# A change to a kernel

A Trainium2 kernel in raw Bass. Each change is traced through the code before it is run; then its result is given, and at the end why.

## The inputs

From the reference program:

~~~python
D_MODEL = 1024
BATCH = 1
SEQ = 256
DEPTH = 2
RNN_WIDTH = D_MODEL // 2
RNN_BLOCKS = 8
RNN_BLOCK = RNN_WIDTH // RNN_BLOCKS
CONV_WIDTH = 4
RGLRU_C = 8.0
ATTN_HEADS = 4
ATTN_HEAD_DIM = 64
ATTN_V_DIM = 2 * ATTN_HEAD_DIM
QK_WIDTH = ATTN_HEADS * 2 * ATTN_HEAD_DIM
ATTN_WIDTH = ATTN_HEADS * ATTN_V_DIM
ROPE_THETA = 10000.0
Q_BLOCK = 128
NEG_INF = -1e30
SSM_WIDTH = D_MODEL // 2
SSM_GROUP = 16
SSM_GROUPS = SSM_WIDTH // SSM_GROUP
SSM_STATE = 64
N_BRANCH = 3
IN_SPLITS = (RNN_WIDTH, 2 * RNN_WIDTH, 2 * RNN_WIDTH + QK_WIDTH, 2 * RNN_WIDTH + 2 * QK_WIDTH, 2 * RNN_WIDTH + 2 * QK_WIDTH + ATTN_WIDTH, 2 * RNN_WIDTH + 2 * QK_WIDTH + ATTN_WIDTH + SSM_WIDTH)
IN_COLS = IN_SPLITS[-1] + N_BRANCH * D_MODEL
N_GROUPS = 4
EXPERTS_PER_GROUP = 8
TOP_K_FINE = 2
EXPERT_FF = D_MODEL // 2
kernel_name = 'hybrid_rglru_diffattn_s5_hmoe'
~~~

The reference program's inputs, by name, type and shape:

~~~text
x: float32 [1, 256, 1024]
positions: int32 [1, 256]
mix_norm_g: float32 [2, 1024]
w_in: float32 [2, 1024, 6144]
conv_w: float32 [2, 4, 512]
conv_b: float32 [2, 512]
rg_wa: float32 [2, 8, 64, 64]
rg_ba: float32 [2, 512]
rg_wx: float32 [2, 8, 64, 64]
rg_bx: float32 [2, 512]
rg_lambda: float32 [2, 512]
lam_q1: float32 [2, 64]
lam_k1: float32 [2, 64]
lam_q2: float32 [2, 64]
lam_k2: float32 [2, 64]
subln_g: float32 [2, 128]
ssm_lambda_re: float32 [2, 32, 64]
ssm_lambda_im: float32 [2, 32, 64]
ssm_b_re: float32 [2, 32, 64, 16]
ssm_b_im: float32 [2, 32, 64, 16]
ssm_c_re: float32 [2, 32, 16, 64]
ssm_c_im: float32 [2, 32, 16, 64]
ssm_d: float32 [2, 32, 16]
ssm_log_dt: float32 [2, 32]
ssm_glu_w: float32 [2, 512, 512]
ssm_glu_b: float32 [2, 512]
proj_rnn: float32 [2, 512, 1024]
proj_attn: float32 [2, 512, 1024]
proj_ssm: float32 [2, 512, 1024]
w_out: float32 [2, 1024, 1024]
ffn_norm_g: float32 [2, 1024]
router_coarse_w: float32 [2, 1024, 4]
router_coarse_b: float32 [2, 4]
router_fine_w: float32 [2, 1024, 32]
router_fine_b: float32 [2, 32]
expert_w1: float32 [2, 4, 8, 1024, 512]
expert_w3: float32 [2, 4, 8, 1024, 512]
expert_w2: float32 [2, 4, 8, 512, 1024]
final_norm_g: float32 [1024]
~~~

## The kernel

This version passes the check below. Parts that the changes do not touch are left out, as marked.

~~~python
from contextlib import ExitStack
import concourse.bass as bass
from concourse import mybir
F32 = mybir.dt.float32
I32 = mybir.dt.int32
ALU = mybir.AluOpType
ACT = mybir.ActivationFunctionType
AX = mybir.AxisListType.X
ds = bass.ds
P = 128
DEPTH = 2
D = 1024
KD = D // P
SEQ = 256
TT = SEQ // P
W = 512
KW = W // P
GATE0 = 6 * W
HEADS = 4
HD = 64
HALF = HD // 2
JT = 16
NS = 64
GI = 16
NEXP = 32
PAIRS = NEXP // 2
SLOTS = 64
FF = 512
MAX_PASSES = SEQ // SLOTS
UNITS = 6
PAIR_UNITS = 12
UNIT = 2048
MIX_UNITS = 36
MIX_FILLS = MIX_UNITS // UNITS
C_ID, C_TRI, C_MASK, C_I64, C_I32, C_FREQ, C_LINIT, C_ONEM, C_I32M = 0, 128, 256, 384, 448, 480, 512, 514, 516
C_COLS = 548
R_DT, R_RE, R_IM, R_MIXG, R_FFNG, R_CW, R_CB, R_BA, R_BX, R_LAM, R_D, R_GLUB, R_SUB = (
    0, 16, 32, 48, 56, 64, 80, 84, 88, 92, 96, 100, 104)
R_ROWS = 105
LATE = 7
EARLY = 4 * (12 - LATE) - 15
PROJ_UNIT, GLU_UNIT, OUT_UNIT = (24, 28, 30), 26, 32
PARAM_ROWS = (
# ... lines 44 to 46 left out
N_ROWS = 1 + len(PARAM_ROWS)
N_PARAMS = 32
A_SMALL = 52, 136
BU_BANK = (4, 6, 4, 6, 4, 4, 4, 4)
MAGIC = 12582912.0
INV_2PI = 0.15915494309189535
PI = 3.141592502593994
PI_2A, PI_2B, PI_2C = 6.28125, 0.0019350051879882812, 3.0199159819567e-07
def mixer_units():
    units = []
    for c in (0, 5, 2, 3, 1, 4):
        units += [("in", c * W, kh) for kh in range(2)]
    for c in range(6):
        units += [("in", GATE0 + c * W, kh) for kh in range(2)]
    units += [("proj", 0, h) for h in range(2)]
    units += [("glu", 0, 0), ("glu", 1, 0)]
    units += [("proj", b, h) for b in (1, 2) for h in range(2)]
    units += [("out", h, kh) for h in range(2) for kh in range(2)]
    assert len(units) == MIX_UNITS
    return units
def hybrid_kernel(nc, a, consts, out):
    ctx = ExitStack()
    with ctx:
        def sb(name, shape, dt=F32):
            return ctx.enter_context(nc.sbuf_tensor(name, shape, dt))
        def sem(name):
            return ctx.enter_context(nc.semaphore(name))
        ring = sb("ring", [P, UNITS, UNIT])
        cst = sb("cst", [P, C_COLS])
# ... lines 76 to 103 left out
        wa = sb("wa", [P, KW, P])
        wx = sb("wx", [P, KW, P])
        bnat = sb("bnat", [P, 2, JT, 2 * GI])
        bmat = sb("bmat", [P, 2, KW, P])
        cdup = sb("cdup", [P, 2, KW, P])
# ... lines 109 to 112 left out
        rsn = sb("rsn", [P, TT, HALF])
        notreset = sb("notreset", [P, SEQ])
        small = sb("small", [P, 160])
# ... lines 116 to 119 left out
        passes = sb("passes", [P, 1], I32)
        passes_f = sb("passes_f", [P, 1])
        ones = sb("ones", [P, P])
        pos_i = sb("pos_i", [P, TT], I32)
        isreset = sb("isreset", [P, SEQ])
        ps = ctx.enter_context(nc.psum_tensor("ps", [P, 8, 512], F32))
# ... lines 126 to 128 left out
        rms_row = sb("rms_row", [P, SEQ])
        ident = cst[:, C_ID:C_ID + P]
        xe = work[:, 0, :].rearrange("p (k s) -> p k s", k=KD)
        ye = work[:, 1, :]
# ... lines 133 to 137 left out
        weighted = attn_o[:, :, P:2 * P]
        ring_ready = [sem(f"ring_ready{i}") for i in range(PAIR_UNITS)]
        unit_used = [sem(f"unit_used{i}") for i in range(PAIR_UNITS)]
        rows_ready, params_ready = sem("rows_ready"), sem("params_ready")
        arena_free = sem("arena_free")
        rotor_base, rotor_ready, rotor_used = sem("rotor_base"), sem("rotor_ready"), sem("rotor_used")
        pool_step = sem("pool_step")
        paced = sem("paced")
        start_ready = sem("start_ready")
        zeroed = sem("zeroed")
        out_ready = sem("out_ready")
        stored = sem("stored")
        layer_sems = []
        def lsem(name):
            s = sem(name)
            layer_sems.append(s)
            return s
        arrive = sem("arrive")
        release_pe, release_act = sem("release_pe"), sem("release_act")
        dve_step, act_step = lsem("dve_step"), lsem("act_step")
        dve_moe_step, act_moe_step = sem("dve_moe_step"), sem("act_moe_step")
        param_cols, col_copied = lsem("param_cols"), lsem("col_copied")
        raw_dt = lsem("raw_dt")
        b_turned, b_copied = lsem("b_turned"), lsem("b_copied")
        c_turned, c_copied = lsem("c_turned"), lsem("c_copied")
# ... lines 163 to 188 left out
        gather_done, xe_out, onehot_ready, weighted_ready = (
            sem("gather_done"), sem("xe_out"), sem("onehot_ready"), sem("weighted_ready"))
        ye_out = sem("ye_out")
        scat_done, scat_read = sem("scat_done"), sem("scat_read")
        rank_moved, layer_out, final_g_ready = sem("rank_moved"), sem("layer_out"), sem("final_g_ready")
        angle_ready, sine_ready = sem("angle_ready"), sem("sine_ready")
        final_in, final_out = sem("final_in"), sem("final_out")
        units = mixer_units()
        def unit(u):
            v = ring[:, u, :] if u < UNITS else arena[:, u - UNITS, :]
            return v.rearrange("p (k n) -> p k n", n=W)
        def mixer_fill(i, l, p0):
            return l * MIX_FILLS + p0 * PAIRS + i // UNITS
        def pair_fill(u, l, g):
            return (l + 1) * MIX_FILLS + g if u < UNITS else g
        def used_in_mixer(eng, i, l, p0):
            eng.wait_ge(unit_used[i % UNITS], mixer_fill(i, l, p0) + 2)
        def used_in_pair(eng, u, l, g):
            eng.wait_ge(unit_used[u], pair_fill(u, l, g) + 2)
        def doubling(eng, tc, tsn, n, power, t0, t1, j0, nj):
            er = pre[:, j0:j0 + nj, power, 0].unsqueeze(2).to_broadcast([P, nj, n])
            ei = pre[:, j0:j0 + nj, power, 1].unsqueeze(2).to_broadcast([P, nj, n])
            c, s = tc[:, :, 0:n], tsn[:, :, 0:n]
            yield eng.tensor_tensor(t0, c, er, ALU.mult)
            yield eng.tensor_tensor(t1, s, ei, ALU.mult)
            yield eng.tensor_tensor(tc[:, :, n:2 * n], t0, t1, ALU.subtract)
            yield eng.tensor_tensor(t0, c, ei, ALU.mult)
            yield eng.tensor_tensor(t1, s, er, ALU.mult)
            yield eng.tensor_tensor(tsn[:, :, n:2 * n], t0, t1, ALU.add)
        rotors = ((tcos[:, :, :], tsin[:, :, :]), tuple(stage[:, t, :].rearrange("p (j s) -> p j s", s=SEQ) for t in range(2)))
        block = ctx.enter_context(nc.Block())
        @block.gpsimd
        def _(pool):
            with pool.Fori(0, DEPTH) as l:
                steps = [0]
                def after(ins):
                    steps[0] += 1
                    ins.then_inc(pool_step, 1)
                    pool.wait_ge(pool_step, steps[0])
                pool.wait_ge(rotor_base, l + 1)
                for k in range(1, 4):
                    if k >= 2:
                        pool.wait_ge(rotor_used, l * 2 + k - 1)
                    pool.sem_inc(paced, 1)
                    tc, tsn = rotors[k % 2]
                    after(pool.tensor_copy(tc[:, :, 0:32], bcos[:, 4 * k:4 * k + 4, :]))
                    after(pool.tensor_copy(tsn[:, :, 0:32], bsin[:, 4 * k:4 * k + 4, :]))
                    for n in (5, 6, 7):
                        nj = min(4, SEQ >> n)
                        for j in range(0, 4, nj):
                            t0, t1 = (rotor_tmp[:, r, 0:nj << n].rearrange("p (j n) -> p j n", j=nj) for r in range(2))
                            for ins in doubling(pool, tc[:, j:j + nj], tsn[:, j:j + nj], 1 << n, n, t0, t1, 4 * k + j, nj):
                                after(ins)
                    pool.sem_inc(rotor_ready, 1)
                pool.sem_clear(pool_step)
        @block.sync
        def _(sp):
            w_in = a["w_in"].rearrange("l (kh k p) n -> l kh p k n", kh=2, p=P)
            w_out = a["w_out"].rearrange("l (kh k p) n -> l kh p k n", kh=2, p=P)
            proj = [a[n].rearrange("l (k p) n -> l p k n", p=P) for n in ("proj_rnn", "proj_attn", "proj_ssm")]
            glu = a["ssm_glu_w"].rearrange("l (h k p) n -> l h p k n", h=2, p=P)
            w1 = a["expert_w1"].rearrange("l g e (kh k p) f -> (l g e) kh p k f", kh=2, p=P)
            w3 = a["expert_w3"].rearrange("l g e (kh k p) f -> (l g e) kh p k f", kh=2, p=P)
            w2 = a["expert_w2"].rearrange("l g e (k p) n -> (l g e) p k n", p=P)
            def one(ap, l):
                v = ap[ds(l, 1)]
                names = " ".join("bcdef"[:len(v.shape) - 1])
                return v.rearrange(f"a {names} -> (a {names.split()[0]}) {' '.join(names.split()[1:])}")
            sp.dma_start(cst[:, :], consts).then_inc(start_ready, 16)
            sp.dma_start(x[:, :, :], a["x"].rearrange("b (t p) d -> (b p) t d", p=P)).then_inc(start_ready, 16)
            with nc.allow_non_contiguous_dma(reason="one position per partition"):
                sp.dma_start(pos_i[:, :], a["positions"].rearrange("b (t p) -> (b p) t", p=P)).then_inc(start_ready, 16)
            sp.dma_start(notreset[:, :].bitcast(I32), a["positions"].to_broadcast([P, SEQ])).then_inc(start_ready, 16)
            sp.wait_ge(zeroed, 1)
            with sp.Fori(0, DEPTH) as l:
                p0 = sp.value_load(passes[0:1, 0:1], min_val=0, max_val=MAX_PASSES * DEPTH)
                loads = [0]
                def load(dst, src):
                    loads[0] += 1
                    sp.dma_start(dst, src).then_inc(params_ready, 16)
                def rows(r, name, n):
                    v = a[name][ds(l, 1)]
                    names = "b c d"[:2 * len(v.shape) - 3]
                    sp.dma_start(raw[r:r + n, :], v.rearrange(f"a {names} -> (a {names})").rearrange("(n p) -> n p", p=P))\
                      .then_inc(rows_ready, 16)
                def fill(u, before, src, hold=False):
                    sp.wait_ge(unit_used[u], before + 1)
                    if hold:
                        sp.sem_inc(paced, 1)
                    src = src.rearrange("a p k n -> (a p) k n")
                    sp.dma_start(unit(u)[:, 0:src.shape[1], :], src).then_inc(ring_ready[u], 16)
                def mixer_units_from(first, end):
                    for i in range(first, end):
                        name, b, c = units[i]
                        if name == "in":
                            src = w_in[ds(l, 1), c, :, :, b:b + W]
                        elif name == "proj":
                            src = proj[b][ds(l, 1), :, :, c * W:(c + 1) * W]
                        elif name == "glu":
                            src = glu[ds(l, 1), b]
                        else:
                            src = w_out[ds(l, 1), c, :, :, b * W:(b + 1) * W]
                        fill(i % UNITS, mixer_fill(i, l, p0), src, hold=(i == 0))
                with nc.allow_non_contiguous_dma(reason="small parameters"):
                    sp.dma_start(ldt[:, :], a["ssm_log_dt"][ds(l, 1)].rearrange("a (j h) -> (a j) h", h=2)).then_inc(rows_ready, 16)
                    for row in PARAM_ROWS:
                        rows(*row)
                mixer_units_from(0, UNITS)
                with nc.allow_non_contiguous_dma(reason="small parameters"):
                    for n, name in enumerate(("ssm_b_re", "ssm_b_im")):
                        b = a[name][ds(l, 1)].rearrange("a (j h) n i -> (a h) n j i", h=2)
                        for h in range(2):
                            load(bnat[NS * h:NS * h + NS, n, :, GI * h:GI * h + GI], b[h])
                    for n, name in enumerate(("ssm_c_re", "ssm_c_im")):
                        c = a[name][ds(l, 1)].rearrange("a (k j h) i n -> (a j) h i k n", k=KW, h=2)
                        for j in range(4):
                            for h in range(2):
                                r = 32 * j + GI * h
                                load(cdup[r:r + GI, n, :, NS * h:NS * h + NS], c[j, h])
                    for t, name in ((wa, "rg_wa"), (wx, "rg_wx")):
                        g = a[name][ds(l, 1)].rearrange("a (k h) i j -> (a h) i k j", h=2)
                        for h in range(2):
                            load(t[64 * h:64 * h + 64, :, 64 * h:64 * h + 64], g[h])
                    for n, name in enumerate(("lam_q1", "lam_k1", "lam_q2", "lam_k2")):
                        load(lamv[:, n, :], a[name][ds(l, 1)].to_broadcast([P, HD]))
                    load(rbias[:, 0:4], a["router_coarse_b"][ds(l, 1)].to_broadcast([P, 4]))
                    load(rbias[:, 4:36], a["router_fine_b"][ds(l, 1)].to_broadcast([P, NEXP]))
                    load(rw[:, :, 0:4], a["router_coarse_w"][ds(l, 1)].rearrange("a (k p) n -> (a p) k n", p=P))
# ... lines 317 to 319 left out
                def fill_pair(p, i):
                    g = p * PAIRS + i
                    u = 0
                    for w in (w1, w3):
                        for kh in range(2):
                            for e in range(2):
                                if u == UNITS:
                                    sp.wait_ge(arena_free, l + 1)
                                    sp.sem_inc(paced, 1)
                                fill(u, pair_fill(u, l, g), w[ds(l * NEXP + i * 2 + e, 1), kh])
                                u += 1
                    for h in range(2):
                        for e in range(2):
                            fill(u, pair_fill(u, l, g), w2[ds(l * NEXP + i * 2 + e, 1), :, :, h * W:(h + 1) * W])
                            u += 1
                with sp.Fori(0, PAIRS) as i:
                    fill_pair(p0, i)
                sp.wait_ge(passes_sp, 1)
                sp.sem_clear(passes_sp)
                p1 = sp.value_load(passes[0:1, 0:1], min_val=0, max_val=MAX_PASSES * DEPTH)
                with sp.If(p0 + 1 < p1):
                    with sp.Fori(p0 + 1, p1) as p:
                        with sp.Fori(0, PAIRS) as i:
                            fill_pair(p, i)
            sp.wait_ge(layer_out, DEPTH)
            sp.dma_start(final_g, a["final_norm_g"].to_broadcast([P, D])).then_inc(final_g_ready, 16)
            sp.wait_ge(out_ready, 1)
            sp.dma_start(out.rearrange("b (t p) d -> (b p) t d", p=P), stage[:, :, :]).then_inc(stored, 16)
            sp.wait_ge(stored, 16)
        @block.tensor
        def _(pe):
            for u in range(PAIR_UNITS):
                pe.nop().then_inc(unit_used[u], 1)
            pe.wait_ge(start_ready, 64)
            pe.wait_ge(zeroed, 1)
            with pe.Fori(0, DEPTH) as l:
                p0 = pe.value_load(passes[0:1, 0:1], min_val=0, max_val=MAX_PASSES * DEPTH)
                pe.nop().then_inc(arrive, 1)
                pe.wait_ge(release_pe, 1)
                pe.sem_clear(release_pe)
                def turn_x(k0, k1):
                    for k in range(k0, k1):
                        for t in range(TT):
                            mm = pe.transpose(ps[:, k // 2, (k % 2) * SEQ + t * P:(k % 2) * SEQ + (t + 1) * P],
                                              x[:, t, k * P:(k + 1) * P], ident)
                    return mm
                def spread_rms(n):
                    pe.wait_ge(diag_ready, n)
                    pe.matmul(ps[:, 4, 0:SEQ], ones[:, :], attn_w[:, :], start=True, stop=True).then_inc(row_done, 1)
                turn_x(0, KD).then_inc(x_turned, 1)
                pe.wait_ge(raw_dt, 1)
                pe.transpose(ps[:, 6, 0:R_ROWS], raw[0:R_ROWS, :], ident[0:R_ROWS, 0:R_ROWS]).then_inc(param_cols, 1)
                spread_rms(1)
                def turn_bc():
                    pe.wait_ge(params_ready, (l + 1) * (16 * N_PARAMS))
                    for n in range(2):
                        for k in range(KW):
                            v = bnat[:, n, 4 * k:4 * k + 4, :].rearrange("p j c -> p (j c)")
                            mm = pe.transpose(ps[:, 4 + n, k * P:(k + 1) * P], v, ident)
                    mm.then_inc(b_turned, 1)
                    pe.wait_ge(col_copied, 1)
                    for n in range(2):
                        for k in range(KW):
                            mm = pe.transpose(ps[:, 6 + n, k * P:(k + 1) * P], cdup[:, n, k, :], ident)
                    mm.then_inc(c_turned, 1)
                def unit_ready(i):
                    pe.wait_ge(ring_ready[i % UNITS], (mixer_fill(i, l, p0) + 1) * 16)
                def in_part(c, kh, t):
                    i = 2 * c + kh
                    if t == 0:
                        if kh == 0 and c >= 2:
                            pe.wait_ge(chunk_out, c - 1)
                        unit_ready(i)
                    for k in range(4):
                        kk = 4 * kh + k
                        mm = pe.matmul(ps[:, 2 * (c % 2) + t, :], xT[:, kk, t * P:(t + 1) * P], unit(i % UNITS)[:, k, :],
                                       start=(kk == 0), stop=(kk == KD - 1))
                    if t == TT - 1:
                        mm.then_inc(unit_used[i % UNITS], 1)
                def in_half(c, kh):
                    for t in range(TT):
                        in_part(c, kh, t)
                def weights_first(bank, wt, m, k, yT, kk, last):
                    return pe.matmul(ps[:, bank + m // 2, (m % 2) * SEQ:(m % 2 + 1) * SEQ], wt[:, k, m * P:(m + 1) * P],
                                     yT[:, kk, :], start=(kk == 0), stop=(kk == last))
                def tile_T(c, m, bank):
                    for k in range(KD):
                        i = 2 * c + k // 4
                        mm = weights_first(bank, unit(i % UNITS), m, k % 4, xT, k, KD - 1)
                        if m == KW - 1 and k % 4 == 3:
                            mm.then_inc(unit_used[i % UNITS], 1)
                    return mm
                def in_half_T(c, h):
                    if h == 0:
                        if c >= 2:
                            pe.wait_ge(chunk_out, c - 1)
                        unit_ready(2 * c)
                        unit_ready(2 * c + 1)
                    for m in (2 * h, 2 * h + 1):
                        tile_T(c, m, 2 * (c % 2))
# ... lines 420 to 433 left out
                def turn_chunk(n):
                    if n == 0:
                        pe.wait_ge(rope_ready, 1)
                        pe.wait_ge(bu_read, 2)
                    else:
                        pe.wait_ge(turn_copied, n)
                    for k in range(KW):
                        for t in range(TT):
                            mm = pe.transpose(ps[:, 6 + k // 2, (k % 2) * SEQ + t * P:(k % 2) * SEQ + (t + 1) * P],
                                              qkv[:, t, n * W + k * P:n * W + (k + 1) * P], ident)
                    mm.then_inc(turned, 1)
                def rgate(n, wt):
                    if n == 0:
                        pe.wait_ge(conv_ready, 1)
                        pe.wait_ge(b_copied, 1)
                    else:
                        pe.wait_ge(c_copied, 1)
                    for k in range(KW):
                        mm = pe.matmul(ps[:, 4 + 2 * n + k // 2, (k % 2) * SEQ:(k % 2 + 1) * SEQ], wt[:, k, :],
                                       work[:, 0, k * SEQ:(k + 1) * SEQ], start=True, stop=True)
                    mm.then_inc(rgate_done, 1)
                def scores(n):
                    h, t = divmod(n, TT)
                    if n == 0:
                        pe.wait_ge(turn_copied, 2)
                        pe.wait_ge(bu_read, 4)
                    else:
                        pe.wait_ge(prob_in, n)
                    for c in range(2):
                        mm = pe.matmul(ps[:, 6 + c, 0:(t + 1) * P], qT[64 * c:64 * c + 64, h, t * P:(t + 1) * P],
                                       kT[64 * c:64 * c + 64, h, 0:(t + 1) * P], start=True, stop=True)
                    mm.then_inc(score_done, 1)
                def turn_w(n):
                    h, t = divmod(n, TT)
                    if n == 0:
                        pe.wait_ge(chunk_out, LATE)
                    pe.wait_ge(w_ready, n + 1)
                    for k in range(t + 1):
                        mm = pe.transpose(ps[:, 2, k * P:(k + 1) * P], attn_w[:, k * P:(k + 1) * P], ident)
                    mm.then_inc(wT_done, 1)
                def attend(n):
                    h, t = divmod(n, TT)
                    pe.wait_ge(wT_out, n + 1)
                    if n >= 1:
                        pe.wait_ge(o_out, n)
                    for k in range(t + 1):
                        mm = pe.matmul(ps[:, 3, 0:P], attn_wT[:, k, :], qkv[:, k, 2 * W + h * P:2 * W + (h + 1) * P],
                                       start=(k == 0), stop=(k == t))
                    mm.then_inc(o_done, 1)
# ... lines 483 to 500 left out
                def cy(k):
                    pe.wait_ge(s_ready, k + 1)
                    for q in range(4):
                        j = 4 * k + q
                        for n, (cm, w) in enumerate(((0, 0), (1, 1), (2, 2), (2, 3))):
                            mm = pe.matmul(ps[32 * q:32 * q + 32, 4, 0:SEQ], ccoef[:, cm, j, :],
                                           work[:, w, q * SEQ:(q + 1) * SEQ], start=(n == 0), stop=(n == 3))
                    mm.then_inc(y_done, 1)
# ... lines 509 to 590 left out
                def out_half(h, kh):
                    i = OUT_UNIT + 2 * h + kh
                    pe.wait_ge(proj_read, 5 + kh)
                    unit_ready(i)
                    wt = unit(i % UNITS)
                    for t in range(TT):
                        for k in range(4):
                            kk = 4 * kh + k
                            mm = pe.matmul(ps[:, 2 * h + t, :], xT[:, kk, t * P:(t + 1) * P], wt[:, k, :],
                                           start=(kk == 0), stop=(kk == KD - 1))
                    mm.then_inc(unit_used[i % UNITS], 1)
                def logits(h):
                    pe.wait_ge(xT_ready, 2 + h)
                    for t in range(TT):
                        for k in range(4 * h, 4 * h + 4):
                            mm = pe.matmul(ps[:, 6 + t, 0:36], xT[:, k, t * P:(t + 1) * P], rw[:, k, :],
                                           start=(k == 0), stop=(k == KD - 1))
                    return mm
# ... lines 609 to 624 left out
                pe.matmul(ps[:, 7, 64:96], ones[:, :], sel[:, 0, :], start=True, stop=False)
                pe.matmul(ps[:, 7, 64:96], ones[:, :], sel[:, 1, :], start=False, stop=True).then_inc(cum_done, 1)
                def gather(ready):
                    pe.wait_ge(onehot_ready, ready)
                    pe.wait_ge(xe_out, ready)
                    for k in range(KD):
                        for t in range(TT):
                            mm = pe.matmul(ps[:, 4 + k // 4, (k % 4) * P:(k % 4 + 1) * P], stage[:, t, k * P:(k + 1) * P],
                                           onehot[:, t, :], start=(t == 0), stop=(t == TT - 1))
                    mm.then_inc(gather_done, 1)
                def scatter(g):
                    for n in range(2 * TT):
                        h, t = divmod(n, TT)
                        pe.wait_ge(scat_read, g * (2 * TT) + n + 1)
                        pe.matmul(ps[:, 7 - n % 2, :], pgT[:, t * P:(t + 1) * P], ye[:, h * W:(h + 1) * W],
                                  start=True, stop=True).then_inc(scat_done, 1)
                pe.wait_ge(xn_ready, 1)
                gather((l + 1) + p0 * PAIRS)
                pe.wait_ge(blank_pair, 1)
                pe.wait_ge(passes_pe, 1)
                pe.sem_clear(passes_pe)
                p1 = pe.value_load(passes[0:1, 0:1], min_val=0, max_val=MAX_PASSES * DEPTH)
                with pe.Fori(p0, p1) as p:
                    with pe.Fori(0, PAIRS) as i:
                        g = p * PAIRS + i
                        pe.wait_ge(xe_out, g + (l + 2))
                        u = 0
                        for n in range(2):
# ... lines 653 to 678 left out
                        for h in range(2):
# ... lines 680 to 688 left out
                            u += 2
                pe.wait_ge(ye_out, p1 * PAIRS + 1)
                pe.wait_ge(pgT_out, p1 * PAIRS + 1)
                scatter(p1 * PAIRS + l)
        @block.scalar
        def _(act):
            act.wait_ge(start_ready, 64)
            act.wait_ge(zeroed, 1)
            act.nop().then_inc(xe_out, 1)
            act.nop().then_inc(ye_out, 1)
            act.nop().then_inc(pgT_out, 1)
            act.wait_ge(angle_ready, 1)
            act.activation(rsn[:, :, :], rsn[:, :, :], ACT.Sin).then_inc(sine_ready, 1)
            act.activation(rc[:, :, :], rc[:, :, :], ACT.Sin).then_inc(sine_ready, 1)
            with act.Fori(0, DEPTH) as l:
                p0 = act.value_load(passes[0:1, 0:1], min_val=0, max_val=MAX_PASSES * DEPTH)
                act.nop().then_inc(arrive, 1)
                act.wait_ge(release_act, 1)
                act.sem_clear(release_act)
                steps = [0]
                def after(ins):
                    steps[0] += 1
                    ins.then_inc(act_step, 1)
                    act.wait_ge(act_step, steps[0])
                def squares(c0, c1, s):
                    for t in range(TT):
                        after(act.activation(work[:, 3, c0:c1], x[:, t, c0:c1], ACT.Square, accum_out=small[:, s + t:s + t + 1]))
                def root(n, v, m):
                    act.wait_ge(var_ready, m)
                    act.activation(v, v, ACT.Sqrt).then_inc(root_ready, 1)
# ... lines 719 to 725 left out
                def serve(m, v, f):
                    act.wait_ge(fn_asked, m + 1)
                    act.activation(v, v, f).then_inc(fn_served, 1)
# ... lines 729 to 746 left out
                def turn_copy(n, dst):
                    act.wait_ge(turned, n + 1)
                    act.activation(dst, ps[:, 6:8, :].rearrange("p b (k s) -> p (b k) s", s=SEQ), ACT.Copy)\
                       .then_inc(turn_copied, 1)
# ... lines 751 to 782 left out
                def exponentials(n):
                    t = n % TT
                    act.wait_ge(prob_in, n + 1)
                    e, r = attn_e[:, n % 2], A_SMALL[n % 2]
                    for c in range(2):
                        ins = act.activation(e[:, c, 0:(t + 1) * P], e[:, c, 0:(t + 1) * P], ACT.Exp,
                                             bias=small[:, r + c:r + c + 1], scale=HD ** -0.5,
                                             accum_out=small[:, r + 2 + c:r + 3 + c])
                        after(ins)
                    act.nop().then_inc(prob_ready, 1)
                def late_chunk(j):
                    c, mh = LATE + j // 2, j % 2
                    if mh == 0:
                        act.wait_ge(late_done, j // 2 + 1)
                    else:
                        used_in_mixer(act, 2 * c + 1, l, p0)
                    k = (c - 6) * KW + 2 * mh
                    act.activation(gatesT[:, k:k + 2, :], ps[:, j % 2, :].rearrange("p (k s) -> p k s", s=SEQ),
                                   ACT.Sigmoid).then_inc(late_out, 1)
# ... lines 802 to 836 left out
                act.wait_ge(fn_asked, 5)
                act.activation(ro[:, 3, :, 8:12], ro[:, 3, :, 8:12], ACT.Exp).then_inc(fn_served, 1)
                act.wait_ge(fn_asked, 6)
                act.activation(small[:, 80:82], small[:, 80:82], ACT.Exp).then_inc(fn_served, 1)
                act.wait_ge(passes_act, 1)
                act.sem_clear(passes_act)
                p1 = act.value_load(passes[0:1, 0:1], min_val=0, max_val=MAX_PASSES * DEPTH)
                def gathered(n):
                    act.wait_ge(gather_done, n)
                    for k in range(KD):
                        ins = act.activation(xe[:, k, :], ps[:, 4 + k // 4, (k % 4) * P:(k % 4 + 1) * P], ACT.Copy,
                                             scale=col[:, R_FFNG + k:R_FFNG + k + 1])
                    ins.then_inc(xe_out, 1)
                gathered((l + 1) + p0 * PAIRS)
                with act.Fori(p0, p1) as p:
                    with act.Fori(0, PAIRS) as i:
                        g = p * PAIRS + i
                        used_in_pair(act, 3, l, g)
                        act.activation(sil, ps[:, 0, :], ACT.Silu).then_inc(silu_out, 1)
# ... lines 856 to 869 left out
        def _(dve):
            steps = [0]
            def after(ins):
                steps[0] += 1
                ins.then_inc(dve_step, 1)
                dve.wait_ge(dve_step, steps[0])
            def tt(o, i0, i1, op):
                after(dve.tensor_tensor(o, i0, i1, op))
            def tsc(o, i0, s1, s2, op0, op1=None):
                after(dve.tensor_scalar(o, i0, s1, s2, op0, op1) if op1 is not None
                      else dve.tensor_scalar(o, i0, s1, None, op0))
            def stt(o, i0, s, i1, op0, op1):
                after(dve.scalar_tensor_tensor(o, i0, s, i1, op0, op1))
            MUL, ADD, SUB, MAX, MIN, EQ = ALU.mult, ALU.add, ALU.subtract, ALU.max, ALU.min, ALU.is_equal
            def reduce_angle(th, kk, c):
                tsc(kk, th, INV_2PI, MAGIC, MUL, ADD)
                tsc(kk, kk, MAGIC, None, SUB)
                for part in (PI_2A, PI_2B, PI_2C):
                    stt(th, kk, -part, th, MUL, ADD)
                tsc(th, th, -PI, PI, MAX, MIN)
                stt(c, th, -1.0, th, MUL, MAX)
                tsc(c, c, -1.0, PI / 2, MUL, ADD)
            for v in (bnat, cdup, wa, wx):
                after(dve.memset(v[:], 0.0))
            after(dve.memset(xrT[:, :, 0:3], 0.0))
            after(dve.memset(ones[:, :], 1.0))
            after(dve.memset(passes_f[:, :], 0.0))
            after(dve.tensor_copy(passes[:, :], passes_f[:, :]))
            dve.nop().then_inc(zeroed, 1)
            dve.nop().then_inc(scat_read, 1)
            dve.nop().then_inc(scat_read, 1)
            dve.wait_ge(start_ready, 64)
            after(dve.tensor_copy(isreset[:, :], notreset[:, :].bitcast(I32)))
            tsc(isreset[:, :], isreset[:, :], 0.0, None, EQ)
            tsc(notreset[:, :], isreset[:, :], -1.0, None, ADD)
            after(dve.tensor_copy(small[:, 0:TT], pos_i[:, :]))
            for t in range(TT):
                tsc(rsn[:, t, :], cst[:, C_FREQ:C_FREQ + HALF], small[:, t:t + 1], None, MUL)
            kk = attn_w[:, 0:TT * HALF].rearrange("p (t e) -> p t e", t=TT)
            reduce_angle(rsn[:, :, :], kk, rc[:, :, :])
            dve.nop().then_inc(angle_ready, 1)
            dve.wait_ge(sine_ready, 2)
            with dve.Fori(0, DEPTH) as l:
                dve.wait_ge(arrive, 2)
                dve.sem_clear(arrive)
                for s in layer_sems:
                    dve.sem_clear(s)
                steps[0] = 0
                dve.nop().then_inc(release_pe, 1)
                dve.nop().then_inc(release_act, 1)
                p0 = dve.value_load(passes[0:1, 0:1], min_val=0, max_val=MAX_PASSES * DEPTH)
                dve.wait_ge(rows_ready, (l + 1) * (16 * N_ROWS))
                after(dve.tensor_copy(raw[0:16, :].rearrange("j (h n) -> j h n", h=2),
                                      ldt[:, :].unsqueeze(2).to_broadcast([16, 2, NS])))
                dve.nop().then_inc(raw_dt, 1)
                def normed(n, m, g0):
                    dve.wait_ge(ss_ready, n)
# ... lines 927 to 1032 left out
                def double(tc, tsn, n, power, t0, t1, j0, nj):
                    for ins in doubling(dve, tc, tsn, n, power, t0, t1, j0, nj):
                        after(ins)
# ... lines 1036 to 1041 left out
                def tables(k, tmp):
                    tc, tsn = rotors[k % 2]
                    after(dve.tensor_copy(tc[:, :, 0:32], bcos[:, 4 * k:4 * k + 4, :]))
                    after(dve.tensor_copy(tsn[:, :, 0:32], bsin[:, 4 * k:4 * k + 4, :]))
                    for n in (5, 6, 7):
                        t0, t1 = (tmp[:, r * 512:r * 512 + (4 << n)].rearrange("p (j n) -> p j n", j=4) for r in range(2))
                        double(tc, tsn, 1 << n, n, t0, t1, 4 * k, 4)
                def turn_in(m):
                    q = 2 * (m % 2)
                    dve.wait_ge(bu_done, m + 1)
                    bank = BU_BANK[m]
                    pr, pi = ps[:, bank:bank + 2, 0:SEQ], ps[:, bank:bank + 2, SEQ:2 * SEQ]
                    c, s = (v[:, q:q + 2, :] for v in rotors[m // 2 % 2])
                    w = [work[:, n, q * SEQ:(q + 2) * SEQ].rearrange("p (j s) -> p j s", j=2) for n in range(4)]
                    tt(w[0], pr, c, MUL)
                    tt(w[1], pi, s, MUL)
                    tt(w[2], pi, c, MUL)
                    tt(w[3], pr, s, MUL)
                    dve.nop().then_inc(bu_read, 1)
                def scans(k, n):
                    for q in range(4):
                        r = slice(q * SEQ, (q + 1) * SEQ)
                        m = MAG[:, 4 * k + q:4 * k + q + 1].to_broadcast([P, SEQ])
                        after(dve.tensor_tensor_scan(work[:, n + 1, r], m, work[:, n, r], 0.0, MUL, ADD))
                def recur_re(k):
                    tt(work[:, 0, :], work[:, 0, :], work[:, 1, :], ADD)
                    tt(work[:, 2, :], work[:, 2, :], work[:, 3, :], SUB)
                    scans(k, 0)
                def recur_im(k):
                    scans(k, 2)
                    c, s = (v.rearrange("p j s -> p (j s)") for v in rotors[k % 2])
                    tt(work[:, 0, :], work[:, 1, :], c, MUL)
                    tt(work[:, 2, :], work[:, 1, :], s, MUL)
                    tt(work[:, 1, :], work[:, 3, :], s, MUL)
                    tt(work[:, 3, :], work[:, 3, :], c, MUL)
                    dve.nop().then_inc(s_ready, 1)
                    if k < 2:
                        dve.nop().then_inc(rotor_used, 1)
                def y_out(k):
                    dve.wait_ge(y_done, k + 1)
                    stt(zT[:, k, :], uT[:, k, :], col[:, R_D + k:R_D + k + 1], ps[:, 4, 0:SEQ], MUL, ADD)
                    dve.nop().then_inc(y_read, 1)
# ... lines 1084 to 1087 left out
                def kws(v):
                    return v.rearrange("p (k s) -> p k s", k=KW)
# ... lines 1090 to 1104 left out
                def masked(n):
                    t = n % TT
                    dve.wait_ge(score_done, n + 1)
                    sc, e, r = ps[:, 6:8, 0:SEQ], attn_e[:, n % 2], A_SMALL[n % 2]
                    if t == 1:
                        after(dve.tensor_copy(e[:, :, 0:P], sc[:, :, 0:P]))
                    tt(e[:, :, t * P:(t + 1) * P], sc[:, :, t * P:(t + 1) * P],
                       mask.unsqueeze(1).to_broadcast([P, 2, P]), ADD)
                    after(dve.tensor_reduce(small[:, r:r + 2], e[:, :, 0:(t + 1) * P], AX, MAX))
                    tsc(small[:, r:r + 2], small[:, r:r + 2], -HD ** -0.5, None, MUL)
                    dve.nop().then_inc(prob_in, 1)
                def weights(n):
                    t = n % TT
                    e, r = attn_e[:, n % 2], A_SMALL[n % 2]
                    dve.wait_ge(prob_ready, n + 1)
                    after(dve.reciprocal(small[:, r + 4:r + 6], small[:, r + 2:r + 4]))
                    tt(small[:, r + 5:r + 6], small[:, r + 5:r + 6], small[:, 88:89], MUL)
                    if n >= 1:
                        dve.wait_ge(wT_done, n)
                    w = attn_w[:, 0:(t + 1) * P]
                    tsc(w, e[:, 0, 0:(t + 1) * P], small[:, r + 4:r + 5], None, MUL)
                    stt(w, e[:, 1, 0:(t + 1) * P], small[:, r + 5:r + 6], w, MUL, ADD)
                    dve.nop().then_inc(w_ready, 1)
                dve.wait_ge(chunk_out, 4)
                flat = work[:, 0, :], work[:, 1, :]
                for t in range(TT):
                    xx = qkv[:, t, 0:2 * W].rearrange("p (h c e) -> p h c e", c=2, e=HALF)
                    t0, t1 = (w.rearrange("p (h c e) -> p h c e", c=2, e=HALF) for w in flat)
                    cb, sbc = (v[:, t, :].unsqueeze(1).unsqueeze(1).to_broadcast([P, 4 * HEADS, 2, HALF]) for v in (rc, rsn))
                    tt(t0, xx, cb, MUL)
                    tt(t1, xx, sbc, MUL)
# ... lines 1136 to 1177 left out
                def gated(n):
                    b, h = divmod(n, 2)
                    used_in_mixer(dve, PROJ_UNIT[b] + h, l, p0)
                    bank = 2 * (n % 2)
                    gt = gatesT[:, b * KD + h * KW:b * KD + (h + 1) * KW, :]
                    mg = mT[:, h * KW:(h + 1) * KW, :]
                    prod = ps[:, bank:bank + 2, :].rearrange("p b (k s) -> p (b k) s", s=SEQ)
                    tt(mg if b == 0 else gt, prod, gt, MUL)
                    if b:
                        tt(mg if b == 1 else xT[:, h * KW:(h + 1) * KW, :], mg, gt, ADD)
                    dve.nop().then_inc(proj_read, 1)
# ... lines 1189 to 1215 left out
                def first_of_max(oh, v, n):
                    io, io_less = (cst[:, c:c + n].unsqueeze(1).to_broadcast([P, TT, n]) for c in (C_I32, C_I32M))
                    after(dve.tensor_reduce(m2, v, AX, MAX))
                    tt(oh, v, m2.unsqueeze(2).to_broadcast([P, TT, n]), EQ)
                    stt(oh, oh, -64.0, io, MUL, ADD)
                    after(dve.tensor_reduce(m3, oh, AX, MIN))
                    tt(oh, io_less, m3.unsqueeze(2).to_broadcast([P, TT, n]), EQ)
# ... lines 1223 to 1252 left out
                def one_hots(e0):
                    for e in range(2):
                        for t in range(TT):
                            ins = dve.tensor_scalar(onehot[:, t, e * SLOTS:(e + 1) * SLOTS], io64,
                                                    rank[:, t, ds(e0 + e, 1)], None, EQ)
                    return ins
                def weigh(e0):
                    for e in range(2):
                        for t in range(TT):
                            ins = dve.tensor_scalar(weighted[:, t, e * SLOTS:(e + 1) * SLOTS], io64,
                                                    rank[:, t, ds(e0 + e, 1)], gate[:, t, ds(e0 + e, 1)], EQ, MUL)
                    return ins
# ... lines 1265 to 1284 left out
                gt = gate[:, :, 0:NEXP]
                tt(gt, oh1, w1s.unsqueeze(2).to_broadcast([P, TT, NEXP]), MUL)
                tt(oh2, oh2, w2s.unsqueeze(2).to_broadcast([P, TT, NEXP]), MUL)
                tt(gt, gt, oh2, ADD)
                after(dve.tensor_copy(gate[:, :, NEXP:], gate[:, :, 0:2]))
                after(dve.memset(ye, 0.0))
                after(dve.memset(pgT, 0.0))
                dve.nop().then_inc(blank_pair, 1)
                weigh(0).then_inc(weighted_ready, 1)
                with dve.Fori(p0, p1) as p:
                    with dve.Fori(0, PAIRS) as i:
                        g = p * PAIRS + i
                        dve.wait_ge(gather_done, g + (l + 1))
                        one_hots(i * 2 + 2).then_inc(onehot_ready, 1)
                        dve.wait_ge(silu_out, g + 1)
# ... lines 1300 to 1313 left out
                for n in range(2 * TT):
                    h, t = divmod(n, TT)
                    dve.wait_ge(scat_done, (p1 * PAIRS + l) * (2 * TT) + n + 1)
                    xh = x[:, t, h * W:(h + 1) * W]
                    dve.tensor_tensor(xh, ps[:, 7 - n % 2, :], xh, ADD).then_inc(scat_read, 1)
                dve.wait_ge(scat_read, (p1 * PAIRS + l + 1) * (2 * TT) + 2)
                dve.nop().then_inc(layer_out, 1)
            done = steps[0]
            after(dve.tensor_copy(small[:, 90:91], ones[:, 0:1]))
            dve.nop().then_inc(final_in, 1)
            dve.wait_ge(final_out, 2)
            tsc(small[:, 2:4], small[:, 0:2], 1.0 / D, 1e-6, MUL, ADD)
            dve.nop().then_inc(final_in, 1)
            dve.wait_ge(final_out, 3)
            after(dve.reciprocal(small[:, 4:6], small[:, 2:4]))
# ... lines 1329 to 1349 left out
def kernel(**inputs):
# ... lines 1351 to 1356 left out
    for name, v in inputs.items():
# ... lines 1358 to 1361 left out
        aps[name] = nc.dram_tensor("in_" + name, v.shape, _mybir.dt.from_np(v.dtype), kind="ExternalInput").ap()
    arrays["consts"] = constants()
    consts = nc.dram_tensor("consts", (P, C_COLS), F32, kind="ExternalInput").ap()
    out = nc.dram_tensor("result", (1, SEQ, D), F32, kind="ExternalOutput").ap()
# ... lines 1366 to 1368 left out
~~~

## The check

Each version is built for the chip and then run in the instruction-level simulator with its race detector on. The run must end, and the outputs must be finite and agree with the reference within bounds. A version can fail by a data race, a semaphore race, a deadlock, NaN or inf, wrong values, a read of memory that it has not written, or a refusal by the build. The simulator fills memory that was never written with NaN and refuses most reads of bytes that still belong to an earlier tile.

## Change 1, to the kernel above

~~~diff
--- before.py
+++ after.py
@@ -143,7 +143,7 @@
         rotor_base, rotor_ready, rotor_used = sem("rotor_base"), sem("rotor_ready"), sem("rotor_used")
         pool_step = sem("pool_step")
         paced = sem("paced")
-        start_ready = sem("start_ready")
+        pos_ready = sem("pos_ready")
         zeroed = sem("zeroed")
         out_ready = sem("out_ready")
         stored = sem("stored")
@@ -152,8 +152,9 @@
             s = sem(name)
             layer_sems.append(s)
             return s
-        arrive = sem("arrive")
-        release_pe, release_act = sem("release_pe"), sem("release_act")
+        router_over, cleared = sem("router_over"), sem("cleared")
+        x_loaded = sem("x_loaded")
+        blocks_zeroed = sem("blocks_zeroed")
         dve_step, act_step = lsem("dve_step"), lsem("act_step")
         dve_moe_step, act_moe_step = sem("dve_moe_step"), sem("act_moe_step")
         param_cols, col_copied = lsem("param_cols"), lsem("col_copied")
@@ -219,6 +220,9 @@
         block = ctx.enter_context(nc.Block())
         @block.gpsimd
         def _(pool):
+            for v in (bnat, cdup, wa, wx):
+                ins = pool.memset(v[:], 0.0)
+            ins.then_inc(blocks_zeroed, 1)
             with pool.Fori(0, DEPTH) as l:
                 steps = [0]
                 def after(ins):
@@ -241,6 +245,11 @@
                                 after(ins)
                     pool.sem_inc(rotor_ready, 1)
                 pool.sem_clear(pool_step)
+                pool.wait_ge(router_over, 3)
+                pool.sem_clear(router_over)
+                for s in layer_sems:
+                    pool.sem_clear(s)
+                pool.sem_inc(cleared, 1)
         @block.sync
         def _(sp):
             w_in = a["w_in"].rearrange("l (kh k p) n -> l kh p k n", kh=2, p=P)
@@ -254,11 +263,11 @@
                 v = ap[ds(l, 1)]
                 names = " ".join("bcdef"[:len(v.shape) - 1])
                 return v.rearrange(f"a {names} -> (a {names.split()[0]}) {' '.join(names.split()[1:])}")
-            sp.dma_start(cst[:, :], consts).then_inc(start_ready, 16)
-            sp.dma_start(x[:, :, :], a["x"].rearrange("b (t p) d -> (b p) t d", p=P)).then_inc(start_ready, 16)
+            sp.dma_start(cst[:, :], consts).then_inc(x_loaded, 16)
+            sp.dma_start(x[:, :, :], a["x"].rearrange("b (t p) d -> (b p) t d", p=P)).then_inc(x_loaded, 16)
             with nc.allow_non_contiguous_dma(reason="one position per partition"):
-                sp.dma_start(pos_i[:, :], a["positions"].rearrange("b (t p) -> (b p) t", p=P)).then_inc(start_ready, 16)
-            sp.dma_start(notreset[:, :].bitcast(I32), a["positions"].to_broadcast([P, SEQ])).then_inc(start_ready, 16)
+                sp.dma_start(pos_i[:, :], a["positions"].rearrange("b (t p) -> (b p) t", p=P)).then_inc(pos_ready, 16)
+            sp.dma_start(notreset[:, :].bitcast(I32), a["positions"].to_broadcast([P, SEQ])).then_inc(pos_ready, 16)
             sp.wait_ge(zeroed, 1)
             with sp.Fori(0, DEPTH) as l:
                 p0 = sp.value_load(passes[0:1, 0:1], min_val=0, max_val=MAX_PASSES * DEPTH)
@@ -294,6 +303,7 @@
                     for row in PARAM_ROWS:
                         rows(*row)
                 mixer_units_from(0, UNITS)
+                sp.wait_ge(blocks_zeroed, 1)
                 with nc.allow_non_contiguous_dma(reason="small parameters"):
                     for n, name in enumerate(("ssm_b_re", "ssm_b_im")):
                         b = a[name][ds(l, 1)].rearrange("a (j h) n i -> (a h) n j i", h=2)
@@ -341,7 +351,7 @@
                     with sp.Fori(p0 + 1, p1) as p:
                         with sp.Fori(0, PAIRS) as i:
                             fill_pair(p, i)
-            sp.wait_ge(layer_out, DEPTH)
+            sp.wait_ge(layer_out, DEPTH + 1)
             sp.dma_start(final_g, a["final_norm_g"].to_broadcast([P, D])).then_inc(final_g_ready, 16)
             sp.wait_ge(out_ready, 1)
             sp.dma_start(out.rearrange("b (t p) d -> (b p) t d", p=P), stage[:, :, :]).then_inc(stored, 16)
@@ -350,13 +360,12 @@
         def _(pe):
             for u in range(PAIR_UNITS):
                 pe.nop().then_inc(unit_used[u], 1)
-            pe.wait_ge(start_ready, 64)
+            pe.wait_ge(x_loaded, 32)
             pe.wait_ge(zeroed, 1)
             with pe.Fori(0, DEPTH) as l:
                 p0 = pe.value_load(passes[0:1, 0:1], min_val=0, max_val=MAX_PASSES * DEPTH)
-                pe.nop().then_inc(arrive, 1)
-                pe.wait_ge(release_pe, 1)
-                pe.sem_clear(release_pe)
+                pe.wait_ge(cleared, l + 1)
+                pe.wait_ge(layer_out, l + 1)
                 def turn_x(k0, k1):
                     for k in range(k0, k1):
                         for t in range(TT):
@@ -365,6 +374,7 @@
                     return mm
                 def spread_rms(n):
                     pe.wait_ge(diag_ready, n)
+                    pe.wait_ge(xe_out, (l + 1) + p0 * PAIRS)
                     pe.matmul(ps[:, 4, 0:SEQ], ones[:, :], attn_w[:, :], start=True, stop=True).then_inc(row_done, 1)
                 turn_x(0, KD).then_inc(x_turned, 1)
                 pe.wait_ge(raw_dt, 1)
@@ -643,6 +653,7 @@
                 pe.wait_ge(blank_pair, 1)
                 pe.wait_ge(passes_pe, 1)
                 pe.sem_clear(passes_pe)
+                pe.nop().then_inc(router_over, 1)
                 p1 = pe.value_load(passes[0:1, 0:1], min_val=0, max_val=MAX_PASSES * DEPTH)
                 with pe.Fori(p0, p1) as p:
                     with pe.Fori(0, PAIRS) as i:
@@ -692,7 +703,7 @@
                 scatter(p1 * PAIRS + l)
         @block.scalar
         def _(act):
-            act.wait_ge(start_ready, 64)
+            act.wait_ge(x_loaded, 32)
             act.wait_ge(zeroed, 1)
             act.nop().then_inc(xe_out, 1)
             act.nop().then_inc(ye_out, 1)
@@ -702,9 +713,8 @@
             act.activation(rc[:, :, :], rc[:, :, :], ACT.Sin).then_inc(sine_ready, 1)
             with act.Fori(0, DEPTH) as l:
                 p0 = act.value_load(passes[0:1, 0:1], min_val=0, max_val=MAX_PASSES * DEPTH)
-                act.nop().then_inc(arrive, 1)
-                act.wait_ge(release_act, 1)
-                act.sem_clear(release_act)
+                act.wait_ge(cleared, l + 1)
+                act.wait_ge(layer_out, l + 1)
                 steps = [0]
                 def after(ins):
                     steps[0] += 1
@@ -840,6 +850,7 @@
                 act.activation(small[:, 80:82], small[:, 80:82], ACT.Exp).then_inc(fn_served, 1)
                 act.wait_ge(passes_act, 1)
                 act.sem_clear(passes_act)
+                act.nop().then_inc(router_over, 1)
                 p1 = act.value_load(passes[0:1, 0:1], min_val=0, max_val=MAX_PASSES * DEPTH)
                 def gathered(n):
                     act.wait_ge(gather_done, n)
@@ -889,8 +900,6 @@
                 tsc(th, th, -PI, PI, MAX, MIN)
                 stt(c, th, -1.0, th, MUL, MAX)
                 tsc(c, c, -1.0, PI / 2, MUL, ADD)
-            for v in (bnat, cdup, wa, wx):
-                after(dve.memset(v[:], 0.0))
             after(dve.memset(xrT[:, :, 0:3], 0.0))
             after(dve.memset(ones[:, :], 1.0))
             after(dve.memset(passes_f[:, :], 0.0))
@@ -898,26 +907,24 @@
             dve.nop().then_inc(zeroed, 1)
             dve.nop().then_inc(scat_read, 1)
             dve.nop().then_inc(scat_read, 1)
-            dve.wait_ge(start_ready, 64)
+            dve.nop().then_inc(cleared, 1)
+            dve.nop().then_inc(layer_out, 1)
+            dve.wait_ge(x_loaded, 32)
+            dve.wait_ge(pos_ready, 32)
             after(dve.tensor_copy(isreset[:, :], notreset[:, :].bitcast(I32)))
             tsc(isreset[:, :], isreset[:, :], 0.0, None, EQ)
             tsc(notreset[:, :], isreset[:, :], -1.0, None, ADD)
-            after(dve.tensor_copy(small[:, 0:TT], pos_i[:, :]))
+            after(dve.tensor_copy(small[:, 8:8 + TT], pos_i[:, :]))
             for t in range(TT):
-                tsc(rsn[:, t, :], cst[:, C_FREQ:C_FREQ + HALF], small[:, t:t + 1], None, MUL)
+                tsc(rsn[:, t, :], cst[:, C_FREQ:C_FREQ + HALF], small[:, 8 + t:9 + t], None, MUL)
             kk = attn_w[:, 0:TT * HALF].rearrange("p (t e) -> p t e", t=TT)
             reduce_angle(rsn[:, :, :], kk, rc[:, :, :])
             dve.nop().then_inc(angle_ready, 1)
-            dve.wait_ge(sine_ready, 2)
+            dve.sem_clear(dve_step)
             with dve.Fori(0, DEPTH) as l:
-                dve.wait_ge(arrive, 2)
-                dve.sem_clear(arrive)
-                for s in layer_sems:
-                    dve.sem_clear(s)
+                p0 = dve.value_load(passes[0:1, 0:1], min_val=0, max_val=MAX_PASSES * DEPTH)
+                dve.wait_ge(cleared, l + 1)
                 steps[0] = 0
-                dve.nop().then_inc(release_pe, 1)
-                dve.nop().then_inc(release_act, 1)
-                p0 = dve.value_load(passes[0:1, 0:1], min_val=0, max_val=MAX_PASSES * DEPTH)
                 dve.wait_ge(rows_ready, (l + 1) * (16 * N_ROWS))
                 after(dve.tensor_copy(raw[0:16, :].rearrange("j (h n) -> j h n", h=2),
                                       ldt[:, :].unsqueeze(2).to_broadcast([16, 2, NS])))
@@ -1125,6 +1132,7 @@
                     tsc(w, e[:, 0, 0:(t + 1) * P], small[:, r + 4:r + 5], None, MUL)
                     stt(w, e[:, 1, 0:(t + 1) * P], small[:, r + 5:r + 6], w, MUL, ADD)
                     dve.nop().then_inc(w_ready, 1)
+                dve.wait_ge(sine_ready, 2)
                 dve.wait_ge(chunk_out, 4)
                 flat = work[:, 0, :], work[:, 1, :]
                 for t in range(TT):
@@ -1290,6 +1298,7 @@
                 after(dve.memset(ye, 0.0))
                 after(dve.memset(pgT, 0.0))
                 dve.nop().then_inc(blank_pair, 1)
+                dve.nop().then_inc(router_over, 1)
                 weigh(0).then_inc(weighted_ready, 1)
                 with dve.Fori(p0, p1) as p:
                     with dve.Fori(0, PAIRS) as i:
@@ -1318,8 +1327,8 @@
                     dve.tensor_tensor(xh, ps[:, 7 - n % 2, :], xh, ADD).then_inc(scat_read, 1)
                 dve.wait_ge(scat_read, (p1 * PAIRS + l + 1) * (2 * TT) + 2)
                 dve.nop().then_inc(layer_out, 1)
-            done = steps[0]
-            after(dve.tensor_copy(small[:, 90:91], ones[:, 0:1]))
+            dve.wait_ge(cleared, DEPTH + 1)
+            steps[0] = 0
             dve.nop().then_inc(final_in, 1)
             dve.wait_ge(final_out, 2)
             tsc(small[:, 2:4], small[:, 0:2], 1.0 / D, 1e-6, MUL, ADD)
~~~

### Trace

1. The diff, in order.
 - Semaphores: `start_ready` becomes `pos_ready` and `x_loaded`. `arrive`, `release_pe` and `release_act` go. `router_over`, `cleared` and `blocks_zeroed` come. All new ones are outside `layer_sems`.
 - Pool start: memsets of `bnat, cdup, wa, wx`, the last one increments `blocks_zeroed`.
 - Pool loop end: waits `router_over` 3, clears it, clears every layer semaphore, increments `cleared`.
 - SP: `cst` and `x` count on `x_loaded`, the two position loads on `pos_ready`. `blocks_zeroed` is waited before the small parameters. The final wait becomes `layer_out` DEPTH + 1.
 - PE and ACT: start waits `x_loaded` 32. The loop top waits `cleared` and `layer_out` at l + 1. Both increment `router_over`.
 - PE `spread_rms`: new wait on `xe_out`.
 - DVE: memsets removed, initial increments of `cleared` and `layer_out`, split start waits, `small[:, 8:10]` for positions, `sem_clear(dve_step)`, later `sine_ready` wait, loop top waits `cleared`, `router_over` increment, new tail.

2. Semaphore total: four names go and five come, a net of one. The Trainium skill's overview gives 256 per core. The growth is one; the full list is partly left out.

3. Start loads. `x_loaded` gets 16 for `cst` and 16 for `x`, so 32 is met only when both are full. PE and ACT wait 32. `pos_ready` gets 16 + 16, and only DVE reads `pos_i` and `notreset` in the printed start code, after `wait_ge(pos_ready, 32)`. DVE also waits `x_loaded` before reading `cst[:, C_FREQ...]`. No partial count of one transfer can satisfy either wait, because each threshold is the full sum.

4. Are the zeros in place before the diagonal-block loads? Pool writes four SBUF buffers, which is legal for it. One increment follows the last memset. A core starts its share of an instruction after finishing its share of the previous one, and completion needs all eight cores' writes drained (the Trainium skill, GPSIMD Engine Reference), so the last completion covers all four. The cross-core read warning concerns readers on Pool, and no Pool instruction reads these. SP waits `blocks_zeroed` before the first `load(bnat...)`; PE reads them after `params_ready`, so the chain is memset, SP, DMA, PE. `rows` goes to `raw`, ahead of the wait, and does not touch them. In layer 1 the semaphore still reads 1, so SP passes.

5. `cleared` by hand. DVE raises it to 1 after `zeroed`. Layer 0 of PE, ACT and DVE wait for 1. Pool raises it to 2 after layer 0's router; layer 1 waits for 2. Pool raises it to 3, and DVE's tail waits DEPTH + 1 = 3. Could Pool's increment meet the wait for 1 instead? Pool's needs three `router_over` increments, one from DVE after its own increment of `cleared`, so the increments are ordered.

6. `layer_out` by hand: 1 at the start, 2 after layer 0, 3 after layer 1. PE and ACT wait 1, then 2. SP waits 3. All increments come from DVE in order, so `final_g` is loaded only after both layers.

7. `router_over`: one increment each from PE, ACT and DVE, so 3 means all. Could a layer 1 increment arrive before Pool's clear? Each engine must first pass `cleared` 2, raised after the clear. Closed.

8. Does Pool clear a layer semaphore that someone still uses?
 - DVE: the last printed `after` before its increment is `memset(pgT, 0.0)`, which is waited. `weigh(0)` increments `weighted_ready`, a plain semaphore. The later printed DVE waits in the layer are on `gather_done`, `silu_out` with g + 1, `scat_done` and `scat_read`, all cumulative.
 - PE: its increment follows waits on `xn_ready`, `blank_pair` and `passes_pe`. Later printed waits (`xe_out`, `ye_out`, `pgT_out`, `scat_read`) use running counts.
 - ACT: its last `fn_served` increments precede the wait on `passes_act`. The gather and Silu waits are cumulative.
 - A threshold that grows with g cannot belong to a per-layer semaphore. Part of the expert loops is left out; nothing printed uses a cleared name after the increments.

9. PE's increment is on a nop, and the PSUM page warns that a nop increment does not prove earlier engine work complete. Could a PE increment on a layer semaphore land after the clear? The last printed router matmul increments `cum_done`. The next, `gather_done`, is not a layer semaphore. `blank_pair` 1 arrives from DVE after the ranks and gates are built, which need the router sums. The exact wait on `cum_done` is in left-out lines; the data flow requires it. ACT's last printed Exp on `small[:, 80:82]` is similarly asked for through `fn_asked` 6 and feeds the DVE weights.

10. `dve_step`: DVE clears it before the loop, after every start `after` has been waited, so value 0 meets `steps[0] = 0`. Layer 1 begins after Pool's clear. The tail waits `cleared` 3 and resets its count, so its first `tsc` waits for 1 from 0. `done` loses its definition; the tail is partly left out, and no printed line reads it. ACT's final part is left out: printed `final_out` thresholds 2 and 3 are consistent with direct increments, but whether it uses `act_step` cannot be read.

11. DVE now enters layer 1 without waiting for PE and ACT to arrive. It first copies `ldt` to `raw[0:16]`; PE's transpose of `raw` belonged to early layer 0, long finished. All scatter matmuls were awaited by `scat_done`. The printed writes to `work` depend on layer 1 products of PE or ACT, and ACT's last `xe` copy precedes its layer 1 work in queue order. Lines of `normed` are left out; `ss_ready` is its first wait.

12. PSUM at the seam. `turn_x` writes banks 0 to 3; all expert results were consumed before the scatter through `ye_out`. The transpose into bank 6 follows `layer_out`, so DVE's reads of banks 6 and 7 are over. Bank 4: the last gather of layer 0 wrote banks 4 and 5, and ACT copied them to `xe`. The new wait covers that copy: `xe_out` starts at 1, layer 0 adds 1 + 16 per pass. With p0 = 1 in layer 1 the total is 18, and the wait is 2 + 16 = 18, exactly the last copy. With four passes it is 66 = 2 + 64. In layer 0 it is 1, met at once. Bank 5 is used later, after `spread_rms(1)` in PE order.

13. Sine tables. ACT writes `rsn` and `rc` after `angle_ready`; DVE first reads the results at `cb, sbc`, after the moved `sine_ready` 2. ACT reaches `squares` only after its wait on `angle_ready`, so `small[:, 8:10]` is finished too. Scratch `kk` in `attn_w` is DVE's own and was waited.

14. `passes`: layer 1's early read by DVE follows its own completed write. PE and ACT read at the top of the loop, and DVE's next write needs their layer work. Each engine's p0 is therefore stable.

15. Weighing: no printed line gives a fault. The riskiest access is `spread_rms` into bank 4 after ACT's last gather copy, which `pe.wait_ge(xe_out, (l + 1) + p0 * PAIRS)` covers. Residual risk lies in left-out tail and expert lines touching `act_step`, `done` or another cleared semaphore, which would show as a hang, a semaphore race or a refusal. The forecast is a pass.

Verdict before the run: it passes the check (chance of passing: 82 in 100).

### Result

The version passed the check.

## Why change 1 passed

A near version read memory that it had not written, or went out of bounds:

~~~text
RuntimeError: Attempt to read data for sbuf tensor small (id: 41) accessed memory that's uninitialized
~~~

From that version to this one:

~~~diff
--- before.py
+++ after.py
@@ -921,5 +921,5 @@
             reduce_angle(rsn[:, :, :], kk, rc[:, :, :])
             dve.nop().then_inc(angle_ready, 1)
-            dve.wait_ge(sine_ready, 2)
+            dve.sem_clear(dve_step)
             with dve.Fori(0, DEPTH) as l:
                 p0 = dve.value_load(passes[0:1, 0:1], min_val=0, max_val=MAX_PASSES * DEPTH)
@@ -1133,4 +1133,5 @@
                     stt(w, e[:, 1, 0:(t + 1) * P], small[:, r + 5:r + 6], w, MUL, ADD)
                     dve.nop().then_inc(w_ready, 1)
+                dve.wait_ge(sine_ready, 2)
                 dve.wait_ge(chunk_out, 4)
                 flat = work[:, 0, :], work[:, 1, :]
~~~

The new `for s in layer_sems: pool.sem_clear(s)` runs only after a layer's router. Layer 0 starts without it, whereas the passing kernel cleared `dve_step` at the top of every layer. The break could come at `steps[0] = 0`. By the printed lines, the start code raises `dve_step` to 18: four steps before `zeroed`, three for the reset masks, one position copy, two angle products and eight in `reduce_angle`.

The added `dve.sem_clear(dve_step)` makes semaphore and Python count agree at 0. Every start `after` has already waited, so no increment is in flight at the clear.

The near version lacks that clear. In layer 0 its waits are met 18 steps early, so `after` no longer holds an instruction until the one before it has completed. Its run read bytes of `small` not yet written. The message names only the tensor; a statistic in the left-out `normed` lines is likely the read. The code's counts decide the case. The Trainium skill's VectorE page adds that a same-engine read of a just-written statistic without a semaphore is stale on trn2; that version on a chip was not run.

The two versions also differ in where `dve.wait_ge(sine_ready, 2)` stands. It now precedes the first printed DVE reads of `rc` and `rsn` in the loop.

The trace in hindsight. The forecast was right. Step 10 decided it: the clear follows awaited start steps and meets `steps[0] = 0`. It did not count the 18 steps left without the clear. Recounted: four semaphore names go and five come; `cleared` ends at 3; `xe_out` needs 18 for one earlier pass and 66 for four. Step 15 named `spread_rms` in bank 4 as the riskiest access; the near run puts a demonstrated hazard at `dve_step`, while removing the `xe_out` wait was not run. Steps 8, 9, 10, 11 and 12 rested partly on left-out lines. The pass settles, for the simulator, the doubts about `done`, `act_step` and the final tail.

To carry over. When a clear moves from the top of a loop body to its end, check the first trip: a semaphore already counted before the loop needs its own clear wherever the expected count restarts at 0.
